# A change to a kernel

A Trainium2 kernel in Tile for eight cores. Each change is traced through the code before it is run; then its result is given, and at the end why.

## The inputs

From the reference program:

~~~python
D_MODEL = 1024
BATCH = 1
SEQ = 256
DEPTH = 1
NSA_HEADS = 8
NSA_KV_GROUPS = 2
NSA_HPG = NSA_HEADS // NSA_KV_GROUPS
NSA_HEAD_DIM = 64
NSA_WIDTH = NSA_HEADS * NSA_HEAD_DIM
NSA_KV_WIDTH = NSA_KV_GROUPS * NSA_HEAD_DIM
CMP_BLK = 32
CMP_STRIDE = 16
CMP_HID = 256
SEL_BLK = 64
N_SEL = 16
WINDOW = 512
Q_BLK = 128
ROPE_THETA = 10000.0
GDN_HEADS = 4
GDN_HEAD_DIM = 128
GDN_WIDTH = GDN_HEADS * GDN_HEAD_DIM
CONV_K = 4
GDN_CHUNK = 64
MIX_WIDTH = NSA_WIDTH + GDN_WIDTH
IN_SPLITS = (NSA_WIDTH, 6 * NSA_KV_WIDTH, 3 * NSA_HEADS, 3 * GDN_WIDTH, GDN_WIDTH, GDN_HEADS, GDN_HEADS)
IN_COLS = NSA_WIDTH + 6 * NSA_KV_WIDTH + 3 * NSA_HEADS + 4 * GDN_WIDTH + 2 * GDN_HEADS
PEER_HEADS = 8
PEER_TOPK = 16
N_KEYS = 128
N_EXPERTS = N_KEYS * N_KEYS
PEER_DKEY = 256
PEER_TBLK = 128
NEG_INF = -1e30
FORCE = 1e4
kernel_name = 'hybrid_nsa_gdn_peer'
_drawn_inputs = setup_float32
def setup_float32(seed: int = 0) -> dict:
    key = jax.random.key(0)
    ks = jax.random.split(key, 20)
    f32 = jnp.float32
    nrm = lambda k, shape, s: jax.random.normal(k, shape, f32) * s
    dt = jnp.exp(jax.random.uniform(ks[10], (DEPTH, GDN_HEADS), f32, math.log(1e-3), math.log(1e-1)))
    return {
        'x': nrm(ks[0], (BATCH, SEQ, D_MODEL), 1.0),
        'attn_norm': 1.0 + nrm(ks[1], (DEPTH, D_MODEL), 0.02),
        'w_in': nrm(ks[2], (DEPTH, D_MODEL, IN_COLS), D_MODEL ** -0.5),
        'nsa_q_gain': 1.0 + nrm(ks[3], (DEPTH, NSA_HEAD_DIM), 0.02),
        'nsa_k_gain': 1.0 + nrm(ks[4], (DEPTH, 3, NSA_HEAD_DIM), 0.02),
        'cmp_pos': nrm(ks[5], (DEPTH, 2, CMP_BLK, NSA_HEAD_DIM), 0.1),
        'cmp_w1': nrm(ks[6], (DEPTH, 2, CMP_BLK * NSA_HEAD_DIM, CMP_HID), (CMP_BLK * NSA_HEAD_DIM) ** -0.5),
        'cmp_w2': nrm(ks[7], (DEPTH, 2, CMP_HID, NSA_HEAD_DIM), CMP_HID ** -0.5),
        'gdn_conv': nrm(ks[8], (DEPTH, CONV_K, 3 * GDN_WIDTH), CONV_K ** -0.5),
        'gdn_a_log': jnp.log(jax.random.uniform(ks[9], (DEPTH, GDN_HEADS), f32, 1.0, 16.0)),
        'gdn_dt_bias': dt + jnp.log(-jnp.expm1(-dt)),
        'gdn_out_gain': 1.0 + nrm(ks[11], (DEPTH, GDN_HEAD_DIM), 0.02),
        'w_out': nrm(ks[12], (DEPTH, MIX_WIDTH, D_MODEL), MIX_WIDTH ** -0.5),
        'ffn_norm': 1.0 + nrm(ks[13], (DEPTH, D_MODEL), 0.02),
        'peer_w_query': nrm(ks[14], (DEPTH, D_MODEL, PEER_HEADS * PEER_DKEY), D_MODEL ** -0.5),
        'peer_subkeys': nrm(ks[15], (DEPTH, 2, N_KEYS, PEER_DKEY // 2), (PEER_DKEY // 2) ** -0.5),
        'peer_u': nrm(ks[16], (DEPTH, N_EXPERTS, D_MODEL), D_MODEL ** -0.5),
        'peer_v': nrm(ks[17], (DEPTH, N_EXPERTS, D_MODEL), 0.5),
    }
def setup_float32(seed=0):
    import zlib
    import numpy as np
    out = dict(_drawn_inputs(seed))
    spreads = {}
    factors = {'nsa_q_gain': 4.114, 'nsa_k_gain': 4.711}
    for name, (base, spread) in spreads.items():
        noise = np.random.default_rng([zlib.crc32(name.encode()), seed]).standard_normal(out[name].shape)
        drawn = base * np.exp(spread * noise) if base else spread * noise
        out[name] = jnp.asarray(drawn.astype(out[name].dtype))
    for name, factor in factors.items():
        out[name] = (out[name] * factor).astype(out[name].dtype)
    return out
def setup_inputs():
    return {k: jnp.asarray(v).astype(jnp.bfloat16) for k, v in setup_float32(0).items()}
~~~

## The kernel

This version passes the check below. Parts that the changes do not touch are left out, as marked.

~~~python
import contextlib
import math
import ml_dtypes
import numpy as np
import concourse.bass as bass
from concourse import mybir
F32 = mybir.dt.float32
BF = mybir.dt.bfloat16
F32R = mybir.dt.float32r
U16 = mybir.dt.uint16
ACT = mybir.ActivationFunctionType
ALU = mybir.AluOpType
AX = mybir.AxisListType
GROUPS = [list(range(8))]
# ... lines 15 to 22 left out
def _constants():
    p = np.arange(128)
    i, j = p[None, :], p[:, None]
    f = {}
    f["ident"] = (i == j).astype(np.float32)
    f["utri"] = (j <= i).astype(np.float32)
    pos = np.arange(256, dtype=np.float64)
    inv = np.exp(-math.log(10000.0) * 2.0 * np.arange(32) / 64)
    ang = pos[:, None] * inv[None]
    cs, sn = np.cos(ang), np.sin(ang)
    f["cos"] = np.concatenate([cs, cs], 1).reshape(2, 128, 64).transpose(1, 0, 2).reshape(128, 128)
    f["sin"] = np.concatenate([sn, sn], 1).reshape(2, 128, 64).transpose(1, 0, 2).reshape(128, 128)
    cend = np.minimum(p * 16 + 31, 255)
    f["ccos"] = np.concatenate([cs[cend], cs[cend]], 1)
    f["csin"] = np.concatenate([sn[cend], sn[cend]], 1)
    f["anyc"] = np.stack([(p >= 31), np.ones(128)], 1).astype(np.float32)
    a = {"ident": f["ident"], "ones": np.ones((128, 128))}
    b = {}
    b["mstu"] = np.where(i > j, 0.0, NEG)
    b["mstl"] = np.where(i < j, 0.0, -NEG)
    b["minc"] = np.where(i >= j, 0.0, NEG)
    b["zero"] = np.zeros((128, 128))
    b["mcau"] = np.where(i <= j, 0.0, NEG)
    n = np.arange(16)
    for tt in range(2):
        b["mc%d" % tt] = np.where((n[None] * 16 + 31 <= tt * 128 + p[:, None]) & (n[None] < 15), 0.0, NEG)
# ... lines 49 to 56 stand in the diff
            off[k] = (at, at + v.shape[1])
            at += v.shape[1]
# ... lines 59 to 72 stand in the diff
        keep = {"ca", "cb", "cf", "wsel", "xsel", "wq", "skn", "ogf", "gfb", "mixT", "mixA", "x2A0", "x2A1", "sA", "pay", "sqx",
                "sS_", "skT", "onr", "eps", "resid", "mhalf"}
        pools = [tc.sbuf_pool(name="pb", bufs=1)]
        phase = [pools[0].__enter__()]
        banks = {"a": 3, "n": 2, "g": 1, "u": 2}
        def T(shape, dt, name, tag=None):
            pool = sb if name in keep or tag in ("g8", "ut") else phase[-1]
            if tag is None:
                return pool.tile(shape, dt, name=name)
            if tag == "t1":
                return pool.tile(shape, dt, name=name, bufs=2)
            return pool.tile(shape, dt, name=name, tag="tag_" + tag, bufs=tags[tag])
        def PS(tag, dt=F32):
            return psp.tile([128, 512 if dt == F32 else 1024], dt, name="b" + tag, tag=tag, bufs=banks[tag])
        def bc(col, n):
            return col.to_broadcast([128, n])
        def bmid(m, a):
            return m.rearrange("p (x b) -> p x b", x=1).to_broadcast([m.shape[0], a, m.shape[1]])
        def bin_(m, b):
            return m.rearrange("p (a x) -> p a x", x=1).to_broadcast([m.shape[0], m.shape[1], b])
        SC.preload_act_table_set("silu_and_others")
        pid = SY.partition_id()
# ... lines 95 to 98 left out
        for tt in range(2):
            SY.dma_start(out=xt[:, tt, :], in_=xsrc[:, tt, :])
        ca = T(list(aarr.shape), BF, "ca")
        SC.dma_start(out=ca[:], in_=adram[:])
        gn = T([8, 2, 128], BF, "gn")
        SC.dma_start(out=gn[:, 0, :], in_=ins["attn_norm"][0].rearrange("(k p) -> k p", p=128))
# ... lines 105 to 107 left out
        def wl(dst, at, n):
            SY.dma_start(out=dst, in_=w_in[:, :, bass.ds(at, n)])
# ... lines 110 to 112 left out
        cf = T(list(farr.shape), F32, "cf")
        cb = T(list(barr.shape), BF, "cb")
# ... lines 115 to 119 left out
        SY.dma_start(out=cwn[:, 0, :], in_=conv[:, bass.ds(hd * 128 + 512, 128)])
        SY.dma_start(out=cwn[:, 1, :], in_=conv[:, bass.ds(hd * 128, 128)])
        wl(Wc[:, :, 256:384], hd * 128 + 1304, 128)
        SY.dma_start(out=cwn[:, 2, 0:64], in_=conv[:, bass.ds(pid * 64 + 1024, 64)])
        SY.dma_start(out=cwn[:, 2, 64:128], in_=conv[:, bass.ds(oth * 64 + 1024, 64)])
        wl(Wt[:, :, 192:193], hd + 3352, 1)
        wl(Wt[:, :, 193:194], hd + 3356, 1)
        SY.dma_start(out=hb[:, 0:1], in_=ins["gdn_dt_bias"][0:1, bass.ds(hd, 1)].to_broadcast([128, 1]))
        SY.dma_start(out=hb[:, 1:2], in_=ins["gdn_a_log"][0:1, bass.ds(hd, 1)].to_broadcast([128, 1]))
        SY.dma_start(out=cf[:], in_=fdram[:])
        SY.dma_start(out=cb[:], in_=bdram[:])
# ... lines 131 to 137 left out
        SY.dma_start(out=qkg[:, 0, :], in_=ins["nsa_q_gain"][0:1, :].to_broadcast([128, 64]))
        SY.dma_start(out=qkg[:, 1, :], in_=ins["nsa_k_gain"][0, 1:2, :].to_broadcast([128, 64]))
        SY.dma_start(out=qkg[:, 2, :], in_=ins["nsa_k_gain"][0, 2:3, :].to_broadcast([128, 64]))
        SY.dma_start(out=kcg[:], in_=ins["nsa_k_gain"][0, 0:1, :].to_broadcast([128, 64]))
        SY.dma_start(out=cpos[:], in_=ins["cmp_pos"][0].rearrange("j i d -> i j d"))
        for jj in range(2):
            src = ins["cmp_w1"][0, jj].rearrange("(i d) h -> d i h", d=64)
            for h in range(2):
                SY.dma_start(out=w1[h][jj * 64 : jj * 64 + 64], in_=src[:, h * 16 : h * 16 + 16, :])
# ... lines 147 to 152 left out
        A = {k: ca[:, a:e] for k, (a, e) in aoff.items()}
        B = {k: cb[:, a:e] for k, (a, e) in boff.items()}
        Fc = {k: cf[:, a:e] for k, (a, e) in foff.items()}
        idb, onesb, idf = A["ident"], A["ones"], Fc["ident"]
        w2b = T([128, 2, 2, 64], BF, "w2b")
        for jj in range(2):
            SY.dma_start(out=w2b[:, jj], in_=ins["cmp_w2"][0, jj].rearrange("(h p) d -> p h d", p=128))
        skn = T([128, 2, 128], BF, "skn")
        SY.dma_start(out=skn[:], in_=ins["peer_subkeys"][0].rearrange("j n d -> n j d"))
        SY.dma_start(out=ogb[64:128, :], in_=ins["gdn_out_gain"][0].rearrange("(p o) -> p o", o=1)[bass.ds((pid % 2) * 64, 64), :])
        SY.dma_start(out=gfb[:], in_=ins["ffn_norm"][0].rearrange("(p o) -> p o", o=1)[bass.ds(pid * 128, 128), :])
        usrc = ins["peer_u"][0].rearrange("(q i p) d -> q p i d", i=4, p=128)
        vsrc = ins["peer_v"][0].rearrange("(q i p) d -> q p i d", i=4, p=128)
# ... lines 166 to 172 stand in the diff
        wq = T([128, 8, 256], BF, "wq")
        wsrc = ins["w_out"][0].rearrange("(s r p) d -> s p r d", s=2, p=64)
        load_uv(u_nat, usrc, "u", 0)
        for h in range(2):
            SY.dma_start(out=wsel[h * 64 : h * 64 + 64], in_=wsrc[h][:, :, bass.ds(pid * 128, 128)])
        SY.dma_start(out=xsel[:], in_=xsrc[:, :, bass.ds(pid * 128, 128)])
        SY.dma_start(out=wq[:], in_=ins["peer_w_query"][0].rearrange("(k p) c -> p k c", p=128))
        for q in range(1, 4):
            load_uv(u_nat, usrc, "u", q)
        uT = [T([128, 8, 512], BF, "uT%d" % q, "ut") for q in range(4)]
# ... lines 183 to 185 left out
        GP.memset(eps[:], 1e-6)
        onec = T([128, 1], F32, "onec")
        GP.memset(onec[:], 1.0)
        mhalf = T([128, 2], F32, "mhalf")
        GP.memset(mhalf[:], -0.5)
        yy = T([128, 2, 128], BF, "yy")
        GP.memset(yy[:], 0.0)
        xc = T([128, 3, 260], F32R, "xc", "sh3")
        zf = T([128, 4], F32, "zf")
        GP.memset(zf[:], 0.0)
        for m in range(3):
            GP.tensor_copy(xc[:, m, 0:4], zf[:])
# ... lines 198 to 200 left out
        def weave(*gens):
            live = [[next(g), i, g] for i, g in enumerate(gens)]
            while live:
                live.sort(key=lambda e: e[:2])
                e = live[0]
                try:
                    e[0] = max(e[0], next(e[2]))
                except StopIteration:
                    live.pop(0)
# ... lines 210 to 223 left out
        def heat(count):
            pw = PS("n")
            for _ in range(2 * count):
                mm(pw[:, 0:256], lhsT=warm[:, 0:128], rhs=warm[:], start=True, stop=True)
        heat(5)
        for tt in range(2):
            SC.activation(junk[:], xt[:, tt, :], ACT.Square, accum_out=ss[:, tt : tt + 1])
            for k in range(8):
                PE.transpose(xp(k)[:, tt * 128 : tt * 128 + 128], xt[:, tt, k * 128 : k * 128 + 128], idb)
            if tt == 0:
                p = PS("g", BF)
                PE.transpose(p[:, 0:8], gn[:, 0, :], idb[0:8, 0:8])
                DVE.tensor_copy(cols[:, 0:8], p[:, 0:8])
            DVE.tensor_scalar(ss[:, tt : tt + 1], ss[:, tt : tt + 1], 1.0 / 1024, 1e-6, ALU.mult, ALU.add)
            GP.tensor_tensor(r[:, tt : tt + 1], ss[:, tt : tt + 1], mhalf[:, tt : tt + 1], ALU.pow)
        for k in range(4):
            SC.activation(xgh[:, k, :], xp(k), ACT.Copy, scale=ga32[:, k : k + 1])
            DVE.tensor_scalar(xgh[:, k + 4, :], xp(k + 4), ga32[:, k + 4 : k + 5], None, ALU.mult)
        for tt in range(2):
            DVE.tensor_scalar(dgh[:, tt, :], idb, r[:, tt : tt + 1], None, ALU.mult)
            DVE.scalar_tensor_tensor(dgl[:, tt, :], idb, r[:, tt : tt + 1], dgh[:, tt, :], ALU.mult, ALU.subtract)
# ... lines 245 to 253 left out
        def widen(m):
            (GP if m else DVE).tensor_tensor(dgw[:, m * 4 : m * 4 + 4, :], bmid(idb, 4), bin_(cw[:, m * 4 : m * 4 + 4], 128), ALU.mult)
# ... lines 256 to 260 left out
        def lows():
            for k in range(8):
                yield (18.6, 19.0, 19.7, 20.3, 20.6, 23.1, 23.5, 24.3)[k]
                DVE.scalar_tensor_tensor(xgl[:, k, :], xp(k), ga32[:, k : k + 1], xgh[:, k, :], ALU.mult, ALU.subtract)
        chan_proj(0)
        p = PS("g", BF)
        for m in range(3):
            PE.transpose(p[:, 4 * m : 4 * m + 4], cwn[:, m, :], idb[0:4, 0:4])
# ... lines 269 to 272 left out
        for s, dg in enumerate((dgh, dgl)):
            mm(pr[:, 0:256], lhsT=onesb, rhs=dg[:].rearrange("p a b -> p (a b)"), start=s == 0, stop=s == 1)
        SC.activation(rbc[:], pr[:, 0:256], ACT.Copy)
# ... lines 276 to 285 left out
        SC.preload_act_table_set("natural_log_exp_and_others")
# ... lines 287 to 292 left out
        onr = T([128, 128], F32R, "onr")
        GP.tensor_copy(onr[:], onesb)
        def quad(ps):
            return ps[:].rearrange("p (a c b) -> p a c b", a=2, c=2)
        def values():
            yield 20.5
            chan.append(PS("n")[:, 0:256])
            chan_proj(2)
            heat(2)
            yield 21.5
            DVE.tensor_tensor(xc[:, 2, 3:259], chan[2], rbc[:], ALU.mult)
            yield 24.8
            p = conv4(2)
            sv = T([128, 384], F32, "sv", "n15")
            xv = T([128, 384], F32, "xv", "n15")
            yield 25.2
            DVE.tensor_scalar(sv[:, 0:256], p[:, 0:256], -85.0, None, ALU.max)
            SC.activation(xv[:, 0:256], p[:, 0:256], ACT.Copy)
            yield 27.0
            SC.activation(sv[:, 0:256], sv[:, 0:256], ACT.Exp, scale=-1.0)
            yield 27.7
            SC.activation(sv[:, 0:256], sv[:, 0:256], ACT.Ln, bias=onec[:])
            yield 28.25
            SC.activation(sv[:, 0:256], sv[:, 0:256], ACT.Exp, scale=-1.0)
            GP.tensor_tensor(vT[:], sv[:, 0:256], xv[:, 0:256], ALU.mult)
        def gdn():
# ... lines 319 to 389 left out
            Ad, X, Al = [], [], []
# ... lines 391 to 430 left out
            R = [X[c][:, :, 1, :] for c in range(2)]
# ... lines 432 to 487 left out
        def turned():
            yield 28.7
            sc3 = yy_["sc3"]
            pt = PS("g", BF)
            for c in range(2):
                c_ = slice(c * 128, c * 128 + 128)
                PE.transpose(pt[:, c_], kq[:, 0, c_], idb)
                PE.transpose(pt[:, 256 + c * 128 : 384 + c * 128], vT[:, c_], idb)
            for at, e, dst, a, s in ((29.05, DVE, vb[:, 0, :], 256, 2), (29.55, SC, kb1[:], 128, 1), (30.15, SC, kd0[:], 0, 0), (30.65, DVE, vb[:, 1, :], 384, 3)):
                yield at
                if e is SC:
                    SC.activation(dst, pt[:, a : a + 128], ACT.Copy, scale=sc3[:, s : s + 1])
                else:
                    DVE.tensor_scalar(dst, pt[:, a : a + 128], sc3[:, s : s + 1], None, ALU.mult)
        def gdn_tail():
            yield 35.8
            po2, os_ = yy_["po2"], yy_["os"]
            for c in range(2):
                DVE.scalar_tensor_tensor(yy[:, c, 64:128], po2[c][:, 0:64], os_[:, c : c + 1], gz[:, c, :], ALU.mult, ALU.mult)
            DVE.tensor_copy(ogf[64:128, 0:1], ogb[64:128, :])
            DVE.tensor_copy(ogf[:, 1:2], gfb[:])
            yield 36.4
            py = PS("a", BF)
            for c in range(2):
                PE.transpose(py[:, c * 128 : c * 128 + 128], yy[:, c, :], idb)
            SC.activation(mixT[64:128, :], py[64:128, 0:256], ACT.Copy, scale=ogf[64:128, 0:1])
        def u_tile(i, eng=None):
            p = PS("u", BF)
            p3 = p[:].rearrange("p (k e) -> p k e", k=8)
            for k in range(8):
                PE.transpose(p3[:, k, :], u_nat[i // 4][:, i % 4, k * 128 : k * 128 + 128], idb)
            o = uT[i // 4][:, :, (i % 4) * 128 : (i % 4) * 128 + 128]
            if (eng or (DVE, SC)[i % 2]) is SC:
                SC.activation(o, p3, ACT.Copy)
            else:
                DVE.tensor_copy(o, p3)
        hx = T([128, 4, 15], F32, "hx")
        hg = T([128, 4, 15], F32, "hg")
        h2_ = T([128, 4, 15], F32, "h2_")
# ... lines 527 to 576 left out
        def compress_k():
# ... lines 578 to 616 left out
            DVE.tensor_tensor(kcr[0:15, 32:64], kcy[0:15, 0, 32:64], kcy[0:15, 1, 0:32], ALU.add)
            DVE.tensor_scalar(dk[0:15, 0:15], idf[0:15, 0:15], kss[0:15, :], None, ALU.mult)
# ... lines 619 to 625 left out
            for tt in range(2):
                mm(pc3[:, tt, 0:15], lhsT=qT[:, tt * 128 : tt * 128 + 128], rhs=kcT[:, 0:15], start=True, stop=False)
                mm(pc3[:, tt, 0:15], lhsT=idb, rhs=B["mc%d" % tt][:, 0:15], start=False, stop=True)
            yield 35.7
            DVE.tensor_reduce(nm[:, :, 2], pc3[:, :, 0:15], AX.X, ALU.max, negate=True)
# ... lines 631 to 640 left out
            for tt in range(2):
                PE.transpose(pct[0:15, tt * 128 : tt * 128 + 128], Pcb[:, tt, 0:15], idb)
            yield 37.7
            DVE.tensor_copy(pcT[0:15].rearrange("p a b -> p (a b)"), pct[0:15, 0:256])
        def compress_v():
            yield 31.3
            ph = PS("u")
            for g in range(4):
                yield 31.3 + 0.45 * g
                hidden(ph, 1, g // 2, g % 2)
            yield 33.6
            gelu(ph, 1)
            yield 34.4
            gelu2(1)
            yield 35.3
            pc = second(1)
            yield 36.2
            SC.activation(vc[0:15, :], pc[0:15, 0:64], ACT.Copy)
# ... lines 659 to 661 left out
        def gates():
            yield 29.5
            pz = PS("u")
            for tt in range(2):
                for k in range(8):
                    if k % 4 == 0:
                        yield 29.6 + 0.8 * tt + 0.1 * k
                    mm(pz[:, tt * 195 : tt * 195 + 195], lhsT=xgh[:, k, tt * 128 : tt * 128 + 128], rhs=Wt[:, k, 194:389], start=k == 0, stop=k == 7)
            yield 31.1
            SC.activation(tok[:, 0, 194:389], pz[:, 0:195], ACT.Copy, scale=r[:, 0:1])
            DVE.tensor_scalar(tok[:, 1, 194:389], pz[:, 195:390], r[:, 1:2], None, ALU.mult)
            yield 31.6
            SC.activation(sg[:], tok[:, :, 194:261], ACT.Exp, scale=-1.0)
            DVE.tensor_scalar(sg[:], sg[:], 1e37, None, ALU.min)
            yield 32.2
            SC.activation(sg[:], sg[:], ACT.Ln, bias=onec[:])
            SC.activation(sg[:], sg[:], ACT.Exp, scale=-1.0)
            GP.tensor_tensor(gz[:], sg[:, :, 3:67], tok[:, :, 197:261], ALU.mult)
            GP.tensor_copy(vsw[:].rearrange("p t a d -> p t (a d)"), tok[:, :, 261:389])
        def attend():
            GP.tensor_scalar(qkg[:, 0, :], qkg[:, 0, :], 0.125, None, ALU.mult)
            for tt in range(2):
                for nm_, dst in (("cos", cosg), ("sin", sing)):
                    GP.tensor_tensor(dst[:, tt], bmid(Fc[nm_][:, tt * 64 : tt * 64 + 64], 3), qkg[:], ALU.mult)
            ptok = [PS("n"), PS("n")]
            for tt in range(2):
                t_ = slice(tt * 128, tt * 128 + 128)
# ... lines 689 to 696 left out
            SC.activation(tok[:, 0, 0:192], ptok[0][:, 0:192], ACT.Copy, scale=r[:, 0:1])
            SC.activation(sqt[:, 0], tok[:, 0, 0:192], ACT.Square)
            yield 29.8
            DVE.tensor_scalar(tok[:, 1, 0:192], ptok[1][:, 0:192], r[:, 1:2], None, ALU.mult)
            SC.activation(sqt[:, 1], tok[:, 1, 0:192], ACT.Square)
            DVE.tensor_reduce(ms[:], sqt[:].rearrange("p t (a d) -> p t a d", a=3), AX.X, ALU.add)
            yield 30.5
            SC.activation(ms[:], ms[:], ACT.Ln, scale=1.0 / 64, bias=eps[:])
            SC.activation(ms[:], ms[:], ACT.Exp, scale=-0.5)
# ... lines 706 to 715 left out
            DVE.tensor_tensor(half(rp, 0), half(yc, 0), half(ys, 1), ALU.subtract)
            DVE.tensor_tensor(half(rp, 1), half(yc, 1), half(ys, 0), ALU.add)
            yield 32.0
            DVE.tensor_tensor(rp[:].rearrange("p t a d -> p (t a) d"), rp[:].rearrange("p t a d -> p (t a) d"), bin_(ms[:].rearrange("p t a -> p (t a)"), 64), ALU.mult)
# ... lines 720 to 723 left out
            for tt in range(2):
                t_ = slice(tt * 128, tt * 128 + 128)
                PE.transpose(pq[0:64, t_], rp[:, tt, 0, :], idf)
                for a in range(2):
                    PE.transpose(pkk3[0:64, a, t_], rp[:, tt, 1 + a, :], idf)
            SC.activation(qT[:], pq[0:64, 0:256], ACT.Copy)
# ... lines 730 to 735 left out
            for tt in (1, 0):
                L = 128 * (tt + 1)
                t_ = slice(tt * 128, tt * 128 + 128)
                s3 = sps[tt][:, 0 : 2 * L].rearrange("p (a l) -> p a l", a=2)
                mm(s3, lhsT=qT[:, t_], rhs=kT[:, :, 0:L], start=True, stop=False)
                mm(s3[:, :, tt * 128 : L], lhsT=idb, rhs=bmid(B["mcau"], 2), start=False, stop=True)
                yield 35.6 - 0.7 * tt
                DVE.tensor_reduce(nm[:, tt, 0:2], s3, AX.X, ALU.max, negate=True)
# ... lines 744 to 746 left out
            for tt in (1, 0):
                L = 128 * (tt + 1)
                yield 36.9 - 0.8 * tt
                DVE.reciprocal(ft[:, tt, 0:2], zs[:, tt, 0:2])
                DVE.tensor_tensor(ft[:, tt, 0:2], ft[:, tt, 0:2], gate[:, tt, 1:3], ALU.mult)
                for a in range(2):
                    DVE.tensor_scalar(Pb[:, tt, a, 0:L], Pf[:, tt, a, 0:L], ft[:, tt, a : a + 1], None, ALU.mult)
                for a in range(2):
                    for b in range(tt + 1):
                        ix = 2 * tt + a * (tt + 1) + b
# ... lines 757 to 762 stand in the diff
                o = pov[0:64, tt * 128 : tt * 128 + 128]
                mm(o, lhsT=vc[0:15, :], rhs=pcT[0:15, tt, :], start=True, stop=False)
                for a in range(2):
                    for b in range(tt + 1):
                        mm(o, lhsT=vsw[:, b, a, :], rhs=pT[:, 2 * tt + a * (tt + 1) + b, :], start=False, stop=(a == 1 and b == tt))
            yield 39.0
            DVE.tensor_copy(mixT[0:64, :], pov[0:64, 0:256])
        skT = T([128, 2, 128], F32, "skT")
        def turns():
# ... lines 772 to 876 stand in the diff
            s2S = T([128, 2, 128], F32, "s2S", "t1")
            for hf in range(2):
                DVE.max(v16[:, hf, 0:8], sS[tt][:, hf, :])
            for hf in range(2):
                DVE.match_replace(s2S[:, hf, :], v16[:, hf, 0:8], sS[tt][:, hf, :], -3e38)
            for hf in range(2):
                DVE.max(v16[:, hf, 8:16], s2S[:, hf, :])
            cand = T([128, 16, 16], F32, "cand", "t1")
            cand2 = T([128, 256], F32, "cand2", "t1")
            ts = T([128, 16], F32, "ts", "t1")
            ti = T([128, 16], U16, "ti", "t1")
            DVE.max_index(i16[:, 0, 0:8], v16[:, 0, 0:8], sS[tt][:, 0, :])
            DVE.tensor_tensor(cand[:], bin_(v16[:, 0], 16), bmid(v16[:, 1], 16), ALU.add)
            DVE.max_index(i16[:, 0, 8:16], v16[:, 0, 8:16], s2S[:, 0, :])
            a, b = cand[:].rearrange("p a b -> p (a b)"), cand2[:]
            DVE.max(ts[:, 0:8], a)
            DVE.max_index(i16[:, 1, 0:8], v16[:, 1, 0:8], sS[tt][:, 1, :])
            DVE.match_replace(b, ts[:, 0:8], a, -3e38)
            DVE.max_index(i16[:, 1, 8:16], v16[:, 1, 8:16], s2S[:, 1, :])
# ... lines 896 to 921 stand in the diff
        def slots(tt):
            psl = PS("u", BF)
            for q in range(3):
                PE.transpose(psl[0:16, q * 128 : q * 128 + 128], pk3[tt][:, q, :], idb)
            slo = T([16, 3, 128], BF, "slo", "t1")
            SC.activation(slo[:].rearrange("p a b -> p (a b)"), psl[0:16, 0:384], ACT.Copy)
# ... lines 928 to 936 stand in the diff
            DVE.tensor_tensor(oh2[tt][:, :, t_], rep[:, :, t_], sl(1), ALU.is_equal)
            DVE.tensor_tensor(oh1[tt][:, :, t_], rep[:, :, t_], sl(0), ALU.is_equal)
            DVE.tensor_tensor(oh1[tt][:, :, t_], oh1[tt][:, :, t_], sl(2), ALU.mult)
        def dense(tt, tq):
            for t4 in range(2):
                pg = PS("n")
                tb = tq * 8 + t4 * 4
                for t1 in range(4):
                    mm(pg[:, t1 * 128 : t1 * 128 + 128], lhsT=oh2[tt][:, :, tb + t1], rhs=oh1[tt][:, :, tb + t1], start=True, stop=True)
                SC.activation(gsd[tt][:].rearrange("p s i t -> p (s i) t")[:, :, tb : tb + 4], pg[:].rearrange("p (t i) -> p i t", t=4), ACT.Copy)
        def exchange(tt):
            g = gin[tt]
            with tc.collective(replica_groups=GROUPS, shared_outs=[g[:]], sems=1, stream="t%d" % tt) as cc:
                inc = cc.remote_dma_broadcast_einops(
# ... lines 951 to 979 stand in the diff
            DVE.tensor_copy(part[:, 4:8, :].rearrange("p a b -> p (a b)"), pout[tt][1][:])
            with tc.collective(replica_groups=GROUPS, shared_outs=[prt[tt][:]], sems=1, stream="t%d" % tt) as cc:
                inc = cc.remote_dma_broadcast_einops(prt[tt][:], part[:], remote_sem=cc.sems[0], rearrange="R p S f -> S p R f")
                cc.wait_inc(cc.sems[0], inc, acquire=[prt[tt][:]])
        def total(tt):
            pf = PS("g")
            for rr in range(8):
                mm(pf[:, 0:128], lhsT=idb, rhs=prt[tt][:, rr, :], start=rr == 0, stop=rr == 7)
            DVE.tensor_tensor(fin[tt][:], pf[:, 0:128], resid[:, tt, :], ALU.add)
            with tc.collective(replica_groups=GROUPS, shared_outs=[res[tt][:]], sems=1, stream="t%d" % tt) as cc:
# ... lines 990 to 1035 stand in the diff
~~~

## The check

Each version is built for the chip and then run in the instruction-level simulator with its race detector on. The run must end, and the outputs must be finite and agree with the reference within bounds. A version can fail by a data race, a semaphore race, a deadlock, NaN or inf, wrong values, a read of memory that it has not written, or a refusal by the build. The simulator fills memory that was never written with NaN and refuses most reads of bytes that still belong to an earlier tile. Tile gives a tile its slot at its first write; tiles of one tag take their slots in the order in which the code first writes them, while other ready work may be reordered; a deadlock over slots is found when the kernel is built.

## Change 1, to the kernel above

~~~diff
--- before.py
+++ after.py
@@ -49,8 +49,7 @@
     b["bd16"] = (i // 16 == j // 16).astype(np.float32)
     for s in (32, 64, 128):
         b["lv%d" % s] = ((i // s == j // s) & (i // (s // 2) < j // (s // 2))).astype(np.float32)
-    b["iota"] = np.broadcast_to(i[:, :16], (128, 16)).astype(np.float32)
-    c = {"rep": np.broadcast_to(np.repeat(p, 16)[None], (128, 2048))}
+    b["iota"] = np.broadcast_to(i, (128, 128)).astype(np.float32)
     def pack(d, dt):
         off, parts, at = {}, [], 0
         for k, v in d.items():
@@ -59,14 +58,14 @@
             parts.append(v.astype(np.float32))
         return off, np.ascontiguousarray(np.concatenate(parts, 1).astype(dt))
     bf = ml_dtypes.bfloat16
-    return pack(f, np.float32), pack(a, bf), pack(b, bf), pack(c, bf)
+    return pack(f, np.float32), pack(a, bf), pack(b, bf)
 def kernel(tc, ins, outs):
     nc = tc.nc
     PE, DVE, SC, GP, SY = nc.tensor, nc.vector, nc.scalar, nc.gpsimd, nc.sync
     out = outs[0]
-    (foff, farr), (aoff, aarr), (boff, barr), (_, rarr) = _constants()
+    (foff, farr), (aoff, aarr), (boff, barr) = _constants()
     fdram, adram = nc.inline_tensor(farr, name="constf"), nc.inline_tensor(aarr, name="consta")
-    bdram, rdram = nc.inline_tensor(barr, name="constb"), nc.inline_tensor(rarr, name="constr")
+    bdram = nc.inline_tensor(barr, name="constb")
     mm = PE.matmul
     with tc.sbuf_pool(name="sb", bufs=1) as sb, tc.psum_pool(name="ps", bufs=1) as psp:
         tags = {"g8": 7, "ut": 4, "x0": 3, "x1": 3, "z0": 2, "z1": 2, "n15": 4, "oh": 2, "gx": 2, "ac": 2, "cf": 2, "pt": 2, "sh1": 1, "sh2": 2, "sh3": 1, "jx": 1}
@@ -166,7 +165,8 @@
         u_nat, v_nat = [], []
         def load_uv(lst, src, name, q):
             t = T([128, 4, 1024], BF, "%s%d" % (name, q), "g8")
-            SY.dma_start(out=t[:], in_=src[q])
+            for h in range(2):
+                SY.dma_start(out=t[:, 2 * h : 2 * h + 2], in_=src[q][:, 2 * h : 2 * h + 2])
             lst.append(t)
         wsel = T([128, 8, 128], BF, "wsel")
         xsel = T([128, 2, 128], BF, "xsel")
@@ -757,6 +757,7 @@
                         PE.transpose(pnt[:, ix * 128 : ix * 128 + 128], Pb[:, tt, a, b * 128 : b * 128 + 128], idb)
             yield 37.6
             SC.activation(pT[:].rearrange("p a b -> p (a b)"), pnt[:, 0:768], ACT.Copy)
+            SC.preload_act_table_set("gelu_apprx_tanh_and_others")
             yield 38.2
             pov = PS("n")
             for tt in range(2):
@@ -772,105 +773,112 @@
             for i in range(3):
                 yield 39.1 + 1.1 * i
                 u_tile(i)
-            yield 42.9
+        def keys_turned():
+            yield 36.0
             p = PS("g", BF)
             for hf in range(2):
                 PE.transpose(p[:, hf * 128 : hf * 128 + 128], skn[:, hf, :], idb)
             SC.activation(skT[:].rearrange("p a b -> p (a b)"), p[:, 0:256], ACT.Copy)
-        weave(lows(), values(), gdn(), compress_k(), compress_v(), gates(), attend(), turned(), gdn_tail(), turns())
-        SC.preload_act_table_set("gelu_apprx_tanh_and_others")
+        weave(lows(), values(), gdn(), compress_k(), compress_v(), gates(), attend(), turned(), gdn_tail(), turns(), keys_turned())
         pools[0].__exit__(None, None, None)
         pools.append(tc.sbuf_pool(name="pd", bufs=1, reuse_waits="tile"))
         phase.append(pools[1].__enter__())
         rep = T([128, 128, 16], BF, "rep")
-        SY.dma_start(out=rep[:].rearrange("p a b -> p (a b)"), in_=rdram[:])
+        GP.tensor_copy(rep[:], bin_(B["iota"], 16))
         mixA = T([128, 8, 256], BF, "mixA")
         with tc.collective(replica_groups=GROUPS, shared_outs=[mixA[:]], sems=1) as cc:
             inc = cc.remote_dma_broadcast_einops(mixA[:], mixT[:], remote_sem=cc.sems[0], repeat="R p t -> S p R t")
             cc.wait_inc(cc.sems[0], inc, acquire=[mixA[:]])
-        for i in range(3, 8):
-            u_tile(i)
         gfs = ogf[:, 1:2]
-        pay = T([128, 2, 256], BF, "pay")
+        pay = [T([128, 256], BF, "pay%d" % tt) for tt in range(2)]
         sqx = T([128, 2, 128], BF, "sqx")
         x2A = [T([128, 8, 256], BF, "x2A%d" % tt) for tt in range(2)]
         sA = T([128, 8, 2], F32, "sA")
-        px = [PS("a"), PS("a")]
-        pss = PS("g")
-        tiles = [slice(0, 128), slice(128, 256)]
-        for tt in range(2):
-            o = px[tt][:, 0:128]
-            mm(o, lhsT=xsel[:, tt, :], rhs=idb, start=True, stop=False)
-            for k in range(8):
-                mm(o, lhsT=wsel[:, k, :], rhs=mixA[:, k, tiles[tt]], start=False, stop=k == 7)
-            SC.activation(pay[:, tt, 0:128], o, ACT.Copy, scale=gfs)
-            DVE.scalar_tensor_tensor(pay[:, tt, 128:256], o, gfs, pay[:, tt, 0:128], ALU.mult, ALU.subtract)
-        for tt in range(2):
-            SC.activation(sqx[:, tt, :], px[tt][:, 0:128], ACT.Square)
-            mm(pss[:, tt : tt + 1], lhsT=sqx[:, tt, :], rhs=onesb[:, 0:1], start=True, stop=True)
         sS_ = T([128, 2], F32, "sS_")
-        DVE.tensor_copy(sS_[:], pss[:, 0:2])
-        with tc.collective(replica_groups=GROUPS, shared_outs=[x2A[0][:], x2A[1][:], sA[:]], sems=3) as cc:
-            pat = "R p f -> S p R f"
-            i0 = cc.remote_dma_broadcast_einops(x2A[0][:], pay[:, 0, :], remote_sem=cc.sems[0], repeat=pat)
-            i1 = cc.remote_dma_broadcast_einops(x2A[1][:], pay[:, 1, :], remote_sem=cc.sems[1], repeat=pat)
-            i2 = cc.remote_dma_broadcast_einops(sA[:], sS_[:], remote_sem=cc.sems[2], repeat=pat)
-            cc.wait_inc(cc.sems[0], i0, acquire=[x2A[0][:]])
-            cc.wait_inc(cc.sems[1], i1, acquire=[x2A[1][:]])
-            cc.wait_inc(cc.sems[2], i2, acquire=[sA[:]])
         resid = T([128, 2, 128], F32, "resid")
-        p = PS("a")
-        for tt in range(2):
-            o = p[:, tiles[tt]]
-            mm(o, lhsT=idb, rhs=xsel[:, tt, :], start=True, stop=False)
-            for k in range(8):
-                mm(o, lhsT=mixA[:, k, tiles[tt]], rhs=wsel[:, k, :], start=False, stop=k == 7)
-        SC.activation(resid[:].rearrange("p a b -> p (a b)"), p[:, 0:256], ACT.Copy)
-        for i in range(8, 12):
-            u_tile(i)
-        pqr = [PS("n"), PS("n")]
-        psc, qry, sS = [], [], []
-        def query(tt, hf):
-            for s in range(2):
-                for m in range(8):
-                    mm(pqr[tt][:, tiles[hf]], lhsT=wq[:, m, tiles[hf]], rhs=x2A[tt][:, m, tiles[s]],
-                       start=(m == 0 and s == 0), stop=(m == 7 and s == 1))
-        def scores(tt):
-            qr = T([128, 2, 128], F32, "qry%d" % tt)
-            SC.activation(qr[:].rearrange("p a b -> p (a b)"), pqr[tt][:, 0:256], ACT.Copy)
-            p = PS("a")
-            for hf in range(2):
-                mm(p[:, tiles[hf]], lhsT=qr[:, hf, :], rhs=skT[:, hf, :], start=True, stop=True)
-            a = T([128, 2, 128], F32, "sS%d" % tt)
-            SC.activation(a[:].rearrange("p a b -> p (a b)"), p[:, 0:256], ACT.Copy)
-            sS.append(a)
-        query(0, 0)
-        query(0, 1)
         r2 = T([128, 2], F32, "r2")
-        DVE.tensor_reduce(r2[:], sA[:].rearrange("p r t -> p t r"), AX.X, ALU.add)
-        DVE.tensor_scalar(r2[:], r2[:], 1.0 / 1024, 1e-6, ALU.mult, ALU.add)
-        GP.tensor_tensor(r2[:], r2[:], mhalf[:], ALU.pow)
+        r2h = T([128, 2], F32, "r2h")
         dg2 = T([128, 2, 128], F32R, "dg2")
         r2b = T([128, 2, 128], BF, "r2b")
-        pr2 = PS("g")
-        for tt in range(2):
-            DVE.tensor_scalar(dg2[:, tt, :], idf, r2[:, tt : tt + 1], None, ALU.mult)
-        r2h = T([128, 2], F32, "r2h")
-        DVE.tensor_scalar(r2h[:], r2[:], 0.5, None, ALU.mult)
-        query(1, 0)
-        scores(0)
-        mm(pr2[:, 0:256], lhsT=onr[:], rhs=dg2[:].rearrange("p a b -> p (a b)"), start=True, stop=True)
-        query(1, 1)
-        scores(1)
-        DVE.tensor_copy(r2b[:].rearrange("p a b -> p (a b)"), pr2[:, 0:256])
-        h2 = [T([128, 8, 128], BF, "h2_%d" % tt) for tt in range(2)]
-        def norm2(tt):
-            DVE.tensor_tensor(h2[tt][:], x2A[tt][:, :, 0:128], bmid(r2b[:, tt, :], 8), ALU.mult)
-        io16 = B["iota"]
+        h2 = T([128, 8, 2, 128], BF, "h2")
+        sS = [T([128, 2, 128], F32, "sS%d" % tt) for tt in range(2)]
+        tiles = [slice(0, 128), slice(128, 256)]
+        io16 = B["iota"][:, 0:16]
         pk3 = [T([128, 3, 16], BF, "pk3%d" % tt) for tt in range(2)]
         sli = [T([128, 3, 16], BF, "sli%d" % tt) for tt in range(2)]
         gin = [T([128, 8, 16, 16], BF, "gin%d" % tt) for tt in range(2)]
-        act = [T([128, 16, 128], BF, "act%d" % tt) for tt in range(2)]
+        act = T([128, 2, 16, 128], BF, "act")
+        oh1 = [T([128, 128, 16], BF, "oh1", "oh") for _ in range(2)]
+        oh2 = [T([128, 128, 16], BF, "oh2", "oh") for _ in range(2)]
+        gsd = [T([128, 8, 16, 16], BF, "gsd", "gx") for _ in range(2)]
+        cfe = [T([128, 16, 128], BF, "cfe", "cf") for _ in range(2)]
+        prt = [T([128, 8, 128], BF, "prt%d" % tt) for tt in range(2)]
+        fin = [T([128, 128], BF, "fin%d" % tt) for tt in range(2)]
+        res = [T([128, 8, 128], BF, "res%d" % tt) for tt in range(2)]
+        od = out[0].rearrange("(t p) (r c) -> p t r c", p=128, r=8)
+        pout, mid = {}, {}
+        def scores():
+            yield 61.8
+            px = [PS("a"), PS("a")]
+            for tt in range(2):
+                o = px[tt][:, 0:128]
+                mm(o, lhsT=xsel[:, tt, :], rhs=idb, start=True, stop=False)
+                for k in range(8):
+                    mm(o, lhsT=wsel[:, k, :], rhs=mixA[:, k, tiles[tt]], start=False, stop=k == 7)
+                SC.activation(pay[tt][:, 0:128], o, ACT.Copy, scale=gfs)
+                DVE.scalar_tensor_tensor(pay[tt][:, 128:256], o, gfs, pay[tt][:, 0:128], ALU.mult, ALU.subtract)
+            yield 63.6
+            pss = PS("g")
+            for tt in range(2):
+                SC.activation(sqx[:, tt, :], px[tt][:, 0:128], ACT.Square)
+                mm(pss[:, tt : tt + 1], lhsT=sqx[:, tt, :], rhs=onesb[:, 0:1], start=True, stop=True)
+            DVE.tensor_copy(sS_[:], pss[:, 0:2])
+            with tc.collective(replica_groups=GROUPS, shared_outs=[x2A[0][:], x2A[1][:], sA[:]], sems=3) as cc:
+                pat = "R p f -> S p R f"
+                i0 = cc.remote_dma_broadcast_einops(x2A[0][:], pay[0][:], remote_sem=cc.sems[0], repeat=pat)
+                i1 = cc.remote_dma_broadcast_einops(x2A[1][:], pay[1][:], remote_sem=cc.sems[1], repeat=pat)
+                i2 = cc.remote_dma_broadcast_einops(sA[:], sS_[:], remote_sem=cc.sems[2], repeat=pat)
+                cc.wait_inc(cc.sems[0], i0, acquire=[x2A[0][:]])
+                cc.wait_inc(cc.sems[1], i1, acquire=[x2A[1][:]])
+                cc.wait_inc(cc.sems[2], i2, acquire=[sA[:]])
+            yield 64.3
+            p = PS("a")
+            for tt in range(2):
+                o = p[:, tiles[tt]]
+                mm(o, lhsT=idb, rhs=xsel[:, tt, :], start=True, stop=False)
+                for k in range(8):
+                    mm(o, lhsT=mixA[:, k, tiles[tt]], rhs=wsel[:, k, :], start=False, stop=k == 7)
+            SC.activation(resid[:].rearrange("p a b -> p (a b)"), p[:, 0:256], ACT.Copy)
+            for tt in range(2):
+                yield 66.5 + 3.2 * tt
+                pqr = PS("n")
+                for hf in range(2):
+                    for s in range(2):
+                        for m in range(8):
+                            mm(pqr[:, tiles[hf]], lhsT=wq[:, m, tiles[hf]], rhs=x2A[tt][:, m, tiles[s]],
+                               start=(m == 0 and s == 0), stop=(m == 7 and s == 1))
+                qr = T([128, 2, 128], F32, "qry%d" % tt)
+                yield 68.7 + 3.2 * tt
+                SC.activation(qr[:].rearrange("p a b -> p (a b)"), pqr[:, 0:256], ACT.Copy)
+                p = PS("a")
+                for hf in range(2):
+                    mm(p[:, tiles[hf]], lhsT=qr[:, hf, :], rhs=skT[:, hf, :], start=True, stop=True)
+                yield 69.75 + 3.2 * tt
+                SC.activation(sS[tt][:].rearrange("p a b -> p (a b)"), p[:, 0:256], ACT.Copy)
+        def norm():
+            yield 68.0
+            DVE.tensor_reduce(r2[:], sA[:].rearrange("p r t -> p t r"), AX.X, ALU.add)
+            DVE.tensor_scalar(r2[:], r2[:], 1.0 / 1024, 1e-6, ALU.mult, ALU.add)
+            GP.tensor_tensor(r2[:], r2[:], mhalf[:], ALU.pow)
+            for tt in range(2):
+                DVE.tensor_scalar(dg2[:, tt, :], idf, r2[:, tt : tt + 1], None, ALU.mult)
+            DVE.tensor_scalar(r2h[:], r2[:], 0.5, None, ALU.mult)
+            yield 69.6
+            pr2 = PS("g")
+            mm(pr2[:, 0:256], lhsT=onr[:], rhs=dg2[:].rearrange("p a b -> p (a b)"), start=True, stop=True)
+            SC.activation(r2b[:].rearrange("p a b -> p (a b)"), pr2[:, 0:256], ACT.Copy)
+            for tt in range(2):
+                GP.tensor_tensor(h2[:, :, tt, :], x2A[tt][:, :, 0:128], bmid(r2b[:, tt, :], 8), ALU.mult)
         def topk(tt):
             v16 = T([128, 2, 16], F32, "v16", "t1")
             i16 = T([128, 2, 16], U16, "i16", "t1")
@@ -896,26 +904,29 @@
             DVE.max(ts[:, 8:16], b)
             DVE.max_index(ti[:, 0:8], ts[:, 0:8], a)
             th = T([128, 16], F32, "th", "t1")
-            gt = T([128, 16], F32, "gt", "t1")
-            gs = T([128, 1], F32, "gs", "t1")
             DVE.tensor_scalar(th[:], ts[:], ts[:, 0:1], r2h[:, tt : tt + 1], ALU.subtract, ALU.mult)
             DVE.max_index(ti[:, 8:16], ts[:, 8:16], b)
             SC.activation(th[:], th[:], ACT.Tanh)
+            mid[tt] = (th, ti, i16)
+        def topk2(tt):
+            th, ti, i16 = mid[tt]
+            gt = T([128, 16], F32, "gt", "t1")
+            gs = T([128, 1], F32, "gs", "t1")
             tab = T([128, 2, 16], U16, "tab", "t1")
             ib = T([128, 2, 16], BF, "ib", "t1")
             DVE.tensor_copy(ib[:], i16[:])
             DVE.tensor_scalar(tab[:, 0], ti[:], 4, None, ALU.logical_shift_right)
             DVE.tensor_scalar(tab[:, 1], ti[:], 15, None, ALU.bitwise_and)
             ei = T([128, 2, 16, 16], BF, "ei", "t1")
+            for hf in range(2):
+                DVE.tensor_tensor(ei[:, hf], bin_(tab[:, hf], 16), bmid(io16, 16), ALU.is_equal)
             DVE.tensor_scalar(gt[:], th[:], -1.0, 1.0, ALU.mult, ALU.add)
             for hf in range(2):
-                DVE.tensor_tensor(ei[:, hf], bin_(tab[:, hf], 16), bmid(io16, 16), ALU.is_equal)
+                DVE.tensor_tensor(ei[:, hf], ei[:, hf], bmid(ib[:, hf], 16), ALU.mult)
             DVE.reciprocal(gt[:], gt[:])
-            for hf in range(2):
-                DVE.tensor_tensor(ei[:, hf], ei[:, hf], bmid(ib[:, hf], 16), ALU.mult)
-            DVE.scalar_tensor_tensor(gt[:], th[:], 1.0, gt[:], ALU.add, ALU.mult)
             with nc.allow_low_precision("integers below 128 are exact"):
                 DVE.tensor_reduce(pk3[tt][:, 0:2, :], ei[:], AX.X, ALU.add)
+            DVE.scalar_tensor_tensor(gt[:], th[:], 1.0, gt[:], ALU.add, ALU.mult)
             DVE.tensor_reduce(gs[:], gt[:], AX.X, ALU.add)
             DVE.reciprocal(gs[:], gs[:])
             DVE.tensor_scalar(pk3[tt][:, 2, :], gt[:], gs[:], None, ALU.mult)
@@ -928,9 +939,6 @@
             with tc.collective(replica_groups=GROUPS, shared_outs=[sli[tt][:]], sems=1, stream="t%d" % tt) as cc:
                 inc = cc.remote_dma_broadcast_einops(sli[tt][:], slo[:], remote_sem=cc.sems[0], rearrange="R k q (S c) -> S (R k) q c")
                 cc.wait_inc(cc.sems[0], inc, acquire=[sli[tt][:]])
-        oh1 = [T([128, 128, 16], BF, "oh1", "oh") for _ in range(2)]
-        oh2 = [T([128, 128, 16], BF, "oh2", "oh") for _ in range(2)]
-        gsd = [T([128, 8, 16, 16], BF, "gsd", "gx") for _ in range(2)]
         def onehot(tt, tq):
             t_ = slice(tq * 8, tq * 8 + 8)
             sl = lambda q: bmid(sli[tt][:, q, t_], 128)
@@ -951,29 +959,73 @@
                     g[:].rearrange("p r i t -> p r (i t)"), gsd[tt][:].rearrange("p s i t -> p s (i t)"),
                     remote_sem=cc.sems[0], rearrange="R p S f -> S p R f")
                 cc.wait_inc(cc.sems[0], inc, acquire=[g[:]])
-        def up(tt, q):
+        def chosen():
+            yield 70.1
+            topk(0)
+            yield 74.2
+            topk2(0)
+            yield 77.2
+            slots(0)
+            topk(1)
+            yield 80.7
+            onehot(0, 0)
+            yield 82.5
+            dense(0, 0)
+            onehot(0, 1)
+            yield 84.4
+            dense(0, 1)
+            exchange(0)
+            topk2(1)
+            yield 88.3
+            slots(1)
+            yield 89.5
+            for q in range(4):
+                coef(0, q)
+            yield 91.5
+            onehot(1, 0)
+            yield 93.3
+            dense(1, 0)
+            onehot(1, 1)
+            yield 95.2
+            dense(1, 1)
+            exchange(1)
+            yield 97.5
+            for q in range(4):
+                coef(1, q)
+        def up(q, ah):
             p = PS("a")
-            for a in range(4):
+            p4 = p[:].rearrange("p (a t c) -> p a t c", a=2, t=2)
+            for a in range(2):
+                a_ = slice((ah * 2 + a) * 128, (ah * 2 + a) * 128 + 128)
                 for k in range(8):
-                    mm(p[:, a * 128 : a * 128 + 128], lhsT=uT[q][:, k, a * 128 : a * 128 + 128], rhs=h2[tt][:, k, :], start=k == 0, stop=k == 7)
-            SC.activation(act[tt][:, q * 4 : q * 4 + 4, :].rearrange("p a b -> p (a b)"), p[:], ACT.Gelu_apprx_tanh)
-        cfe = [T([128, 16, 128], BF, "cfe", "cf") for _ in range(2)]
-        pout = {}
+                    mm(p4[:, a], lhsT=uT[q][:, k, a_], rhs=h2[:, k], start=k == 0, stop=k == 7)
+            i = q * 4 + ah * 2
+            SC.activation(act[:, :, i : i + 2, :].rearrange("p t i c -> p i t c"), p4, ACT.Gelu_apprx_tanh)
+        def experts():
+            for i in range(3, 5):
+                yield 58.9 + 0.1 * i
+                u_tile(i)
+            for i in range(5, 8):
+                yield 64.6 + 0.1 * i
+                u_tile(i)
+            for i in range(8, 12):
+                yield 72.5 + 0.01 * i
+                u_tile(i, SC)
+            for j in range(8):
+                yield 74.6 + 2.1 * j
+                up(j // 2, j % 2)
+                if j in (1, 2, 3, 4):
+                    yield 74.6 + 2.1 * j + 1.7
+                    u_tile(11 + j, SC)
         def coef(tt, q):
             i_ = slice(q * 4, q * 4 + 4)
             split = lambda x: x.rearrange("p i (r t) -> p i r t", r=8)
-            DVE.tensor_tensor(split(cfe[tt][:, i_, :]), split(act[tt][:, i_, :]), gin[tt][:, :, i_, :].rearrange("p r i t -> p i r t"), ALU.mult)
+            DVE.tensor_tensor(split(cfe[tt][:, i_, :]), split(act[:, tt, i_, :]), gin[tt][:, :, i_, :].rearrange("p r i t -> p i r t"), ALU.mult)
         def down(tt, i):
             if i == 0:
                 pout[tt] = [PS("a"), PS("a" if tt == 0 else "n")]
             for dh in range(2):
                 mm(pout[tt][dh][:], lhsT=cfe[tt][:, i, :], rhs=v_nat[i // 4][:, i % 4, dh * 512 : dh * 512 + 512], start=i == 0, stop=i == 15)
-        od = out[0].rearrange("(t p) (r c) -> p t r c", p=128, r=8)
-        prt, fin, res = {}, {}, {}
-        for tt in range(2):
-            prt[tt] = T([128, 8, 128], BF, "prt%d" % tt)
-            fin[tt] = T([128, 128], BF, "fin%d" % tt)
-            res[tt] = T([128, 8, 128], BF, "res%d" % tt)
         def scatter(tt):
             part = T([128, 8, 128], BF, "part", "pt")
             SC.activation(part[:, 0:4, :].rearrange("p a b -> p (a b)"), pout[tt][0][:], ACT.Copy)
@@ -990,46 +1042,19 @@
                 inc = cc.remote_dma_broadcast_einops(res[tt][:], fin[tt][:], remote_sem=cc.sems[0], repeat="R p f -> S p R f")
                 cc.wait_inc(cc.sems[0], inc, acquire=[res[tt][:]])
             SY.dma_start(out=od[:, tt], in_=res[tt][:])
-        norm2(0)
-        topk(0)
-        for i in range(12, 16):
-            u_tile(i, SC)
-        for q in range(3):
-            up(0, q)
-        slots(0)
-        norm2(1)
-        topk(1)
-        up(0, 3)
-        up(1, 0)
-        up(1, 1)
-        slots(1)
-        onehot(0, 0)
-        onehot(0, 1)
-        dense(0, 0)
-        up(1, 2)
-        dense(0, 1)
-        exchange(0)
-        up(1, 3)
-        onehot(1, 0)
-        onehot(1, 1)
-        for q in range(4):
-            coef(0, q)
-        for i in range(4):
-            down(0, i)
-        dense(1, 0)
-        dense(1, 1)
-        exchange(1)
-        for i in range(4, 16):
-            down(0, i)
-        for q in range(4):
-            coef(1, q)
-        scatter(0)
-        for i in range(10):
-            down(1, i)
-        total(0)
-        for i in range(10, 16):
-            down(1, i)
-        scatter(1)
-        total(1)
+        def mixed():
+            for i in range(16):
+                yield 91.6 + 0.53 * i
+                down(0, i)
+            yield 100.2
+            scatter(0)
+            for i in range(16):
+                yield 100.4 + 0.53 * i
+                down(1, i)
+                if i == 10:
+                    total(0)
+            scatter(1)
+            total(1)
+        weave(scores(), norm(), chosen(), experts(), mixed())
         order.__exit__(None, None, None)
         pools[1].__exit__(None, None, None)
~~~

### Trace

1. The hunks, in order.
   - `b["iota"]` grows from 16 to 128 columns. The `rep` constant, `rarr` and `rdram` go.
   - `load_uv` splits its DMA in two halves (tag g8).
   - `attend` gains a `preload_act_table_set` at 37.6.
   - The `skn` transposes (PSUM tag g) move from 42.9 in `turns` to `keys_turned` at 36.0.
   - `rep` is written by GP instead of a DMA.
   - `pay` becomes two tiles, and `h2` and `act` become single tiles over both `tt`.
   - The second phase becomes five generators under `weave` (PSUM a, n, g, u; tags oh, gx, cf).
   - `topk` is split, with `mid` passing tiles. `up` computes both `tt` at once.

2. Does the new `rep` hold the old values? `i` is (1,128), so iota is (128,128) with column value j. `bin_(B["iota"], 16)` is [128,128,16] with value a at (a,b). The old constant, `np.repeat(p, 16)`, had a at flat index 16a+b, which is the same. GP reads and writes SBUF only. `io16 = B["iota"][:, 0:16]` restores the old view.

3. `load_uv`: for h=0 and h=1 the slices are `0:2` and `2:4` on both sides, each [128,2,1024]. They cover all four blocks. The slot is taken at the first half's write, and the last two of the eight loads, those of `v_nat[3]`, still need u_nat[0]'s release by `u_tile(3)`. That tile depends on no later load.

4. Space: cb grows by 112*2 = 224 bytes per partition. `pay0` and `pay1` are not in `keep`, so 1024 bytes move from `sb` to `pd`. `h2` (4096 bytes) and `act` (8192) equal their former pairs. Net growth is 224 bytes, and the total cannot be formed.

5. Does the weave order trace every write before its read? `weave` runs the smallest time first and clamps with `max`.
   - 59.2, 59.3: u_tile 3, 4. 61.8: px, pay. 63.6: sS_ and the collective filling x2A and sA. 64.3: resid. 65.1 to 65.3: u_tile 5 to 7.
   - 66.5: query 0. 68.0: norm reads sA and writes r2h. 68.7: qry0. 69.6: r2b, h2.
   - 69.75: `sS[0]`. The next yield is 66.5+3.2 = 69.7, clamped to 69.75, so query 1 follows.
   - 70.1: topk(0) reads sS[0] and r2h, both written. 71.9 and 72.95 produce sS[1], while topk(1) comes at 77.2.

6. Experts: u_tile 8 to 11 run at 72.58 to 72.61, before `up(0,0)` at 74.6. After j=1,2,3,4 come u_tile 12,13,14,15, the last at 74.6+8.4+1.7 = 84.7. `up(3,0)` is j=6 at 87.2 and reads blocks 12 and 13. `up(3,1)` is j=7 at 89.3 and reads 14 and 15. All are written by then.

7. The narrowest margin is `coef(0, q)` at 89.5, which reads all 16 rows of `act[:, 0]`. The last writer is j=7 at 89.3, and `chosen` is at 89.5 by its own yield. The j=7 body is therefore traced first; a margin of 0.2 suffices because the order is fixed while building. gin[0] comes from `exchange(0)` at 84.4.

8. Continuing: down(0,0) at 91.6 follows the coef step. coef(1) at 97.5 follows exchange(1) at 95.2, and down(1,0) at 100.4 follows that. `total(0)` after i=10 follows `scatter(0)` at 100.2. `coef` is defined below `chosen`, but before `weave` calls it, so the name exists.

9. `up` shapes: `p4[:, a]` is [128,2,128] and `h2[:, k]` is [128,2,128], so N = 256. Two 256-column halves fill 512 fp32, one bank. Groups a=0 and a=1 share a bank; the second start clears bits over the bank, not data, as the Trainium skill's PSUM page states. Group 0 has finished all eight k by then, so its sums stay. The output `act[:, :, i : i + 2, :]` rearranged to p i t c matches p4's a,t,c, with i = 4q+2ah as row base.

10. Tag "oh": four tiles share two slots. First writes are oh2[0], oh1[0] at 80.7, then oh2[1], oh1[1] at 91.5. The last reads of the first pair are in `dense(0, 1)` at 84.4, traced before. gx and cf each hold two tiles in two slots. The "t1" tiles are per name with two buffers, so th, ti and i16 survive from topk to topk2 for both `tt`.

11. PSUM in the second phase.
    - Tag a (3): px takes two and is last read at 63.6. resid takes the third. Scores and up tiles are each drained before the ring comes back. pout[0] takes two at 91.6, after up's last at 89.3. pout[1] takes the third.
    - Tag n (2): pqr, dense (last at 95.2), then pout[1][1].
    - Tag g: pss, pr2 and pf each end before the next.
    No cycle appears.

12. GP's `h2` product takes x2A[:, :, 0:128] and `bmid(r2b[:, tt, :], 8)`, both [128,8,128] in SBUF. r2b is written by SC from PSUM, so GP touches no PSUM. In topk2 the reduce to BF stays inside `allow_low_precision`, and gt's reciprocal still precedes its final product.

13. The removed waits: the DMA of `rep` leaves SY, and `onehot` now depends on the GP write. Per-stream collective order is kept: t0 runs sli, gin, prt, res, and so does t1. The untagged x2A collective's sends still precede the sends of both streams, through sS into pk3.

14. Does `keys_turned` at 36.0 meet a live g tile? The tag has one bank. The printed g user nearby, `pt` in `turned`, ends at 30.65. The tiles pc3, pct, pnt and `second(1)`'s pc (read at 36.2) have their PS lines left out. A g tile open across 36.0 would make the skn transposes wait on its release. No printed line shows one. The skT copy follows its transposes at once, so a later g tile is not held back.

15. The gelu preload at 37.6: the printed Exp and Ln users (values by 28.25, gates by 32.2, attend's norm at 30.5) are earlier. What is printed after it on SC is `u_tile`'s Copy, which the Trainium skill lists as filler in every set.

16. Weighing: no printed line breaks. The riskiest new access in view is coef(0) reading `act`, closed by 89.3 preceding 89.5 in `live.sort`. The remaining risk is the single g bank at 36.0, a slot deadlock if a hidden tile spans it. The forecast is that the version passes.

Verdict before the run: it passes the check (chance of passing: 77 in 100).

### Result

The version passed the check.

## Why change 1 passed

A near version read memory that it had not written, or went out of bounds:

~~~text
concourse.bass_interp.WorkerFailure: Worker process crashed during simulation: 1 (exit code 1), 3 (exit code 1), 4 (exit code 1), 5 (exit code 1), 6 (exit code 1), 7 (exit code 1)
Worker 1 raised RuntimeError: Attempt to read data for sbuf tensor act_1075 (id: 179) accessed memory that's potentially conflicting with
- xin_378 (line 83, id: 88)
(The other workers' errors are in this exception's `raised`, and on stderr.)
~~~

From that version to this one:

~~~diff
--- before.py
+++ after.py
@@ -979,4 +979,5 @@
             yield 88.3
             slots(1)
+            yield 89.5
             for q in range(4):
                 coef(0, q)
~~~

The risky read is `coef(0, q)` in `chosen`. For q = 3 it reads rows 12 to 15 of `act[:, 0]`, and rows 14 and 15 are written only by `up(3, 1)`, the j = 7 trip of `experts`, at 74.6 + 2.1*7 = 89.3.

`weave` runs the generator with the smallest time and so fixes the order in which the code is traced. Tile takes dependencies from that order: a read traced before its write gets no edge from it.

Here `yield 89.5` stands between `slots(1)` and the `coef` loop. At 88.3 `chosen` runs `slots(1)` and stops at 89.5. `experts`, at 89.3, runs its last `up` first, and then `coef` reads sixteen written rows.

The near version lacks only that yield. Its four `coef` calls follow `slots(1)` in the 88.3 trip, before `up(3, 1)` is traced. Rows 12 and 13 were written at 87.2; rows 14 and 15 were not. The message fits: a read of `act_1075` met bytes that potentially conflict with `xin_378`, a different tensor. It names no reading instruction, but `coef` is the only reader of `act` in the second phase, and of its calls only `coef(0, 3)` is traced before all its rows are written.

The deciding order comes from the code, and the refusal from the message. What the chip would do is not run.

The trace in hindsight. Step 7 decided it: j = 7 at 89.3 comes before `coef` at 89.5. The near run, which traces `coef(0, q)` in the 88.3 trip, bears out that this order carries the result.

Step 15 has one false statement: "What is printed after it on SC is `u_tile`'s Copy". The printed SC work after that preload also includes Square in `scores`, Tanh in `topk` and `Gelu_apprx_tanh` in `up`.

Step 14 left its doubt open, because the PS lines of pc3, pct, pnt and pc are left out. The pass settles that no slot deadlock arises there in this build. Step 4 could not form a space total; the build accepted the kernel.

To carry over. When a single-order schedule is replaced by generators merged on time stamps, list for each read whose writer is in another generator the stamp of the last writer of every row it touches, and check that the yield above the reader has a later stamp.
